# A change to a kernel

A Trainium2 kernel in Tile. Each change is traced through the code before it is run; then its result is given, and at the end why.

## The inputs

From the reference program:

~~~python
D_MODEL = 2048
BATCH = 1
SEQ = 256
DEPTH = 1
N_MEM = 256
HG_HEADS = 16
HG_KDIM = 128
HG_VDIM = 128
D_HG = HG_HEADS * HG_KDIM
D_HG_V = HG_HEADS * HG_VDIM
M2_HEADS = 32
M2_HEADDIM = 64
D_M2 = M2_HEADS * M2_HEADDIM
M2_GROUPS = 8
M2_DSTATE = 128
M2_CONV = 4
D_XBC = D_M2 + 2 * M2_GROUPS * M2_DSTATE
CHUNK = 64
XA_HEADS = 4
XA_HEADDIM = D_MODEL // XA_HEADS
D_FF = 5632
FFN_CONV = 3
NORM_EPS = 1e-6
M2_NORM_EPS = 1e-5
LB_FLOOR = 1e-30
IN_SPLITS = (D_HG, D_HG, D_HG_V, D_HG_V, D_M2, D_XBC, M2_HEADS, D_MODEL, D_MODEL)
N_IN = D_HG + D_HG + D_HG_V + D_HG_V + D_M2 + D_XBC + M2_HEADS + D_MODEL + D_MODEL
kernel_name = "hybrid_hgrn2_mamba2_gated_xattn_convglu"
_drawn_inputs = setup_inputs
def setup_inputs(seed: int = 0) -> dict:
    key = jax.random.key(seed)
    ks = jax.random.split(key, 32)
    L = DEPTH
    f32 = jnp.float32
    def nrm(k, shape, scale):
        return jax.random.normal(k, shape, f32) * scale
    dt0 = jnp.exp(jax.random.uniform(ks[8], (L, M2_HEADS), f32) * (math.log(0.1) - math.log(0.001))
                  + math.log(0.001))
    return {
        "x": nrm(ks[0], (BATCH, SEQ, D_MODEL), 1.0),
        "mem": nrm(ks[1], (BATCH, N_MEM, D_MODEL), 1.0),
        "mix_norm_g": 1.0 + nrm(ks[2], (L, D_MODEL), 0.02),
        "w_in": nrm(ks[3], (L, D_MODEL, N_IN), D_MODEL ** -0.5),
        "hg_lb_logits": 1.0 + nrm(ks[4], (L, D_HG), 0.3),
        "hg_norm_g": 1.0 + nrm(ks[5], (L, D_HG_V), 0.02),
        "m2_conv_w": nrm(ks[6], (L, M2_CONV, D_XBC), M2_CONV ** -0.5),
        "m2_conv_b": nrm(ks[7], (L, D_XBC), 0.02),
        "m2_dt_bias": dt0 + jnp.log(-jnp.expm1(-dt0)),
        "m2_A_log": jnp.log(jax.random.uniform(ks[9], (L, M2_HEADS), f32, 1.0, 16.0)),
        "m2_D": 1.0 + nrm(ks[10], (L, M2_HEADS), 0.1),
        "m2_norm_g": 1.0 + nrm(ks[11], (L, D_M2), 0.02),
        "w_branch_hg": nrm(ks[12], (L, D_HG_V, D_MODEL), D_HG_V ** -0.5),
        "w_branch_m2": nrm(ks[13], (L, D_M2, D_MODEL), D_M2 ** -0.5),
        "w_out": nrm(ks[14], (L, D_MODEL, D_MODEL), D_MODEL ** -0.5),
        "mem_norm_g": 1.0 + nrm(ks[15], (D_MODEL,), 0.02),
        "xa_norm_g": 1.0 + nrm(ks[16], (L, D_MODEL), 0.02),
        "xa_wq": nrm(ks[17], (L, D_MODEL, D_MODEL), D_MODEL ** -0.5),
        "xa_wkv": nrm(ks[18], (L, D_MODEL, 2 * D_MODEL), D_MODEL ** -0.5),
        "xa_wo": nrm(ks[19], (L, D_MODEL, D_MODEL), D_MODEL ** -0.5),
        "ffn_norm_g": 1.0 + nrm(ks[20], (L, D_MODEL), 0.02),
        "ffn_w_up": nrm(ks[21], (L, D_MODEL, 2 * D_FF), D_MODEL ** -0.5),
        "ffn_conv_w": nrm(ks[22], (L, FFN_CONV, D_FF), FFN_CONV ** -0.5),
        "ffn_conv_b": nrm(ks[23], (L, D_FF), 0.02),
        "ffn_w_down": nrm(ks[24], (L, D_FF, D_MODEL), D_FF ** -0.5),
        "final_norm_g": 1.0 + nrm(ks[25], (D_MODEL,), 0.02),
    }
def setup_inputs(seed=0):
    import zlib
    import numpy as np
    out = dict(_drawn_inputs(seed))
    spreads = {}
    factors = {'hg_norm_g': 5.746,
     'm2_conv_b': 4.096,
     'm2_norm_g': 6.069,
     'mem_norm_g': 8.0,
     'xa_norm_g': 8.0,
     'ffn_norm_g': 4.325,
     'ffn_conv_b': 6.233,
     'final_norm_g': 2.725}
    for name, (base, spread) in spreads.items():
        noise = np.random.default_rng([zlib.crc32(name.encode()), seed]).standard_normal(out[name].shape)
        drawn = base * np.exp(spread * noise) if base else spread * noise
        out[name] = __import__('jax').numpy.asarray(drawn.astype(out[name].dtype))
    for name, factor in factors.items():
        out[name] = (out[name] * factor).astype(out[name].dtype)
    return out
~~~

## The kernel

This version passes the check below.

~~~python
from contextlib import ExitStack
import numpy as np
import concourse.bass as bass
import concourse.tile as tile
from concourse import mybir
from concourse._compat import with_exitstack
F32 = mybir.dt.float32
F32R = mybir.dt.float32r
I32 = mybir.dt.int32
U8 = mybir.dt.uint8
AF = mybir.ActivationFunctionType
ALU = mybir.AluOpType
AX = mybir.AxisListType
PSUM = bass.MemoryType.PSUM
DRAM = bass.MemoryType.DRAM
P = 128
T = 256
D = 2048
KD = D // P
FF = 5632
KF = FF // P
FP = 4
FPK = KF // FP
HEADS = 16
GROUPS = 8
EPS = 1e-6
M2_EPS = 1e-5
LN2 = 0.6931471805599453
LEVELS = (1, 2, 4, 8, 16, 32, 64)
PCOLS = {}
_off = 0
for _n, _w in (("mem_g", KD), ("mix_g", KD), ("xa_g", KD), ("ffn_g", KD), ("fin_g", KD),
               ("hg_g", KD), ("m2_g", KD), ("lb", KD), ("m2_cw", 128), ("m2_cb", 32),
               ("m2_d", KD), ("f_cw", KF * 3), ("f_cb", KF), ("dtb", 1), ("alog", 1)):
    PCOLS[_n] = (_off, _w)
    _off += _w
NPAR = _off
SMALL = 5
B = 32
MASKW = SMALL * B
CONSTW = P + T + P + B
@with_exitstack
def hybrid_trunk(ctx, tc, xT, memT, par, cst, msk, w_ka, w_va, w_hg, w_hv, w_ghg, w_bhg, w_dt,
                 w_m2, w_gm2, w_bm2, w_out, w_q, w_o, w_up, w_dn, outT):
    nc = tc.nc
    V, S, G, PE = nc.vector, nc.scalar, nc.gpsimd, nc.tensor
    cp = ctx.enter_context(tc.tile_pool(name="cp", bufs=1))
    dp = ctx.enter_context(tc.tile_pool(name="dp", bufs=1, space=DRAM))
    big = ctx.enter_context(tc.tile_pool(name="big", bufs=1))
    wp = ctx.enter_context(tc.tile_pool(name="wp", bufs=3))
    pj = ctx.enter_context(tc.tile_pool(name="pj", bufs=4, space=PSUM))
    pl = ctx.enter_context(tc.tile_pool(name="pl", bufs=2, space=PSUM))
    pm_ = ctx.enter_context(tc.tile_pool(name="pmisc", bufs=2, space=PSUM))
    nc.scalar.preload_act_table_set("natural_log_exp_and_others")
    order = [w_ka[n] for n in range(KD)]
    for h in range(HEADS):
        if h % 4 == 0:
            order += [w_hv[h // 4, i] for i in range(4)]
        order += [w_hg[h, i] for i in range(3)]
    order += [w_dt[0]] + [w_m2[0, i] for i in range(6)]
    for n in range(KD):
        order += [w_ghg[n], w_bhg[n]]
    for g in range(1, GROUPS):
        order += [w_m2[g, i] for i in range(6)]
    NF = 3
    order += [w_gm2[n] for n in range(NF)]
    for n in range(KD):
        if n + NF < KD:
            order.append(w_gm2[n + NF])
        order.append(w_bm2[n])
    order += [w_out[n] for n in range(KD)]
    order += [w_q[n] for n in range(KD)]
    order += [w_va[g, i] for g in range(4) for i in range(4)]
    order += [w_o[n] for n in range(KD)]
    order += [w_up[c, i] for c in range(KF) for i in range(2)]
    order += [w_dn[n, i] for n in range(KD) for i in range(FP)]
    AHEAD = 2
    WB = 5
    ready = []
    state = {"issued": 0, "used": 0}
    def halves(w, c, d):
        raw, cols, parts = w
        half = (cols // 256) * 128
        a, b = (0, half) if c < half else (half, cols)
        if c == a:
            hi = wp.tile([P, 1024], F32R, name="hi", bufs=WB)
            lo = wp.tile([P, 1024], F32R, name="lo", bufs=WB)
            parts.append((a, b, hi, lo))
        _, _, hi, lo = parts[-1]
        S.copy(out=hi[:, c - a:d - a], in_=raw[:, c:d])
        V.tensor_tensor(out=lo[:, c - a:d - a], in0=raw[:, c:d],
                        in1=hi[:, c - a:d - a].bitcast(F32), op=ALU.subtract)
    def fetch():
        src = order[state["issued"]]
        state["issued"] += 1
        w = (wp.tile([P, 2048], F32, name="raw", bufs=3), src.shape[1], [])
        return src, w
    def issue():
        src, w = fetch()
        cols = w[1]
        nc.sync.dma_start(out=w[0][:, 0:cols], in_=src)
        half = (cols // 256) * 128
        halves(w, 0, half)
        halves(w, half, cols)
        ready.append(w[2])
    background = []
    def step():
        for gen in list(background):
            if next(gen, False) is False:
                background.remove(gen)
    def drain():
        while background:
            step()
    def weights():
        step()
        while state["issued"] < min(state["used"] + 1 + AHEAD, len(order)):
            issue()
        state["used"] += 1
        return viewer(ready.pop(0))
    def viewer(parts):
        def view(j, width):
            for a, b, hi, lo in parts:
                if a <= j * width < b:
                    o = j * width - a
                    return hi[:, o:o + width], lo[:, o:o + width]
        return view
    def mm_pair(ps, w, j, hl, first, last):
        wh, wl = w(j, P)
        if last:
            PE.matmul(ps[:, 0:T], lhsT=wl, rhs=hl[:, 0:T], start=False, stop=False)
            PE.matmul(ps, lhsT=wh, rhs=hl, start=first, stop=True)
        else:
            PE.matmul(ps, lhsT=wh, rhs=hl, start=first, stop=False)
            PE.matmul(ps[:, 0:T], lhsT=wl, rhs=hl[:, 0:T], start=False, stop=False)
    def project(hl):
        w = weights()
        ps = pj.tile([P, 512], F32, name="proj")
        for k in range(KD):
            mm_pair(ps, w, k, hl[:, k, :], k == 0, k == KD - 1)
        return ps
    def project_tok(hl):
        ps = [pj.tile([P, 512], F32, name="proj") for _ in range(2)]
        for i in range(4):
            w = weights()
            for j in range(4):
                k = 4 * i + j
                wh, wl = w(j, 512)
                for g in range(2):
                    x1 = hl[:, k, g * P:(g + 1) * P]
                    x2 = hl[:, k, T + g * P:T + (g + 1) * P]
                    PE.matmul(ps[g], lhsT=x1, rhs=wh, start=(k == 0), stop=False)
                    PE.matmul(ps[g], lhsT=x1, rhs=wl, start=False, stop=False)
                    PE.matmul(ps[g], lhsT=x2, rhs=wh, start=False, stop=(k == KD - 1))
        return ps
    def join(pool, ps, out):
        tmp = pool.tile([P, T], F32, name="jt", bufs=2)
        S.copy(out=tmp, in_=ps[:, T:2 * T])
        V.tensor_tensor(out=out, in0=ps[:, 0:T], in1=tmp, op=ALU.add)
    def join_add(pool, ps, res, out):
        tmp = pool.tile([P, T], F32, name="jt", bufs=2)
        V.tensor_tensor(out=out, in0=ps[:, 0:T], in1=res, op=ALU.add)
        S.copy(out=tmp, in_=ps[:, T:2 * T])
        V.tensor_tensor(out=out, in0=out, in1=tmp, op=ALU.add)
    def split_scaled(dst, src, g):
        S.activation(out=dst[:, 0:T], in_=src, func=AF.Copy, scale=g)
        V.scalar_tensor_tensor(out=dst[:, T:2 * T], in0=src, scalar=g, in1=dst[:, 0:T].bitcast(F32),
                               op0=ALU.mult, op1=ALU.subtract)
    def split(dst, src):
        S.copy(out=dst[:, 0:T], in_=src)
        V.tensor_tensor(out=dst[:, T:2 * T], in0=src, in1=dst[:, 0:T].bitcast(F32), op=ALU.subtract)
    def rsqrt(out, ps, scale, eps_t):
        S.activation(out=out, in_=ps, func=AF.Ln, bias=eps_t, scale=scale)
        S.activation(out=out, in_=out, func=AF.Exp, scale=-0.5)
    def sumsq(pool, acc, src, first):
        if first:
            S.activation(out=acc, in_=src, func=AF.Square)
        else:
            sq = pool.tile([P, T], F32, name="sq", bufs=2)
            S.activation(out=sq, in_=src, func=AF.Square)
            V.tensor_tensor(out=acc, in0=acc, in1=sq, op=ALU.add)
    def row_rsqrt(pool, out, acc):
        ps = pm_.tile([P, 512], F32, name="misc")
        PE.matmul(ps[:, 0:T], lhsT=ones, rhs=acc, start=True, stop=True)
        rsqrt(out, ps[:, 0:T], 1.0 / D, eps_t)
    def col_rsqrt(out, acc):
        ps = pm_.tile([P, 512], F32, name="misc")
        for g in range(2):
            PE.matmul(ps[:, g:g + 1], lhsT=acc[:, g * P:(g + 1) * P], rhs=ones[:, 0:1],
                      start=True, stop=True)
        rsqrt(out, ps[:, 0:2], 1.0 / D, eps_t)
    s1 = big.tile([P, KD, 512], F32R, name="s1")
    s2 = big.tile([P, KD, 512], F32R, name="s2")
    par_t = cp.tile([P, NPAR], F32, name="par_t")
    cst_t = cp.tile([P, CONSTW], F32, name="cst_t")
    msk_t = cp.tile([P, MASKW], U8, name="msk_t")
    ones = cp.tile([P, P], F32, name="ones")
    eps_t = cp.tile([P, 1], F32, name="eps_t")
    eps2_t = cp.tile([P, 1], F32, name="eps2_t")
    G.memset(ones, 1.0)
    G.memset(eps_t, EPS)
    G.memset(eps2_t, M2_EPS)
    def pc(name, i=0, n=1):
        o, _ = PCOLS[name]
        return par_t[:, o + i:o + i + n]
    eye = cst_t[:, 0:P]
    smask = cst_t[:, P:P + T]
    tri = cst_t[:, P + T:P + T + P]
    eyeb = cst_t[:, P + T + P:CONSTW]
    kT_d = dp.tile([P, KD, T], F32, name="kT_d")
    h2_d = dp.tile([P, KD, T], F32, name="h2_d")
    cum_d = dp.tile([32, T], F32, name="cum_d")
    r_mc = cp.tile([P, 2], F32, name="r_mc")
    with tc.tile_pool(name="st", bufs=1) as st:
        mraw = st.tile([P, KD, T], F32, name="mraw")
        xraw = st.tile([P, KD, T], F32, name="xraw")
        mski = st.tile([P, MASKW], I32, name="mski")
        macc = st.tile([P, T], F32, name="macc")
        xacc = st.tile([P, T], F32, name="xacc")
        r_mb = st.tile([P, T], F32, name="r_mb")
        r_xb = st.tile([P, T], F32, name="r_xb")
        nc.sync.dma_start(out=par_t[:, 0:8 * KD], in_=par[:, 0:8 * KD])
        first = [fetch() for _ in range(3)]
        pss = [pj.tile([P, 512], F32, name="proj") for _ in first]
        for q in range(4):
            nc.sync.dma_start(out=mraw[:, 4 * q:4 * q + 4, :], in_=memT[:, 4 * q:4 * q + 4, :])
            for src, w in first:
                nc.sync.dma_start(out=w[0][:, 512 * q:512 * q + 512],
                                  in_=src[:, 512 * q:512 * q + 512])
            for k in range(4 * q, 4 * q + 4):
                split_scaled(s1[:, k, :], mraw[:, k, :], pc("mem_g", k))
            for (_, w), ps in zip(first, pss):
                halves(w, 512 * q, 512 * q + 512)
                for k in range(4 * q, 4 * q + 4):
                    mm_pair(ps, viewer(w[2]), k, s1[:, k, :], k == 0, k == KD - 1)
        state["used"] = len(first)
        for n in range(KD):
            ps = pss[n] if n < len(pss) else project(s1)
            if n == 0:
                for k in range(KD):
                    sumsq(st, macc, mraw[:, k, :], k == 0)
                row_rsqrt(st, r_mb, macc)
                col_rsqrt(r_mc, macc)
            if n == 2:
                for i in range(2):
                    nc.sync.dma_start(out=xraw[:, 8 * i:8 * i + 8, :], in_=xT[:, 8 * i:8 * i + 8, :])
            if n == 3:
                nc.sync.dma_start(out=par_t[:, 8 * KD:NPAR], in_=par[:, 8 * KD:NPAR])
                nc.sync.dma_start(out=cst_t, in_=cst)
                nc.sync.dma_start(out=mski, in_=msk)
                for k in range(KD):
                    sumsq(st, xacc, xraw[:, k, :], k == 0)
                row_rsqrt(st, r_xb, xacc)
            if 4 <= n < 12:
                for k in (2 * n - 8, 2 * n - 7):
                    u = st.tile([P, T], F32, name="u", bufs=2)
                    V.scalar_tensor_tensor(out=u, in0=xraw[:, k, :], scalar=pc("mix_g", k),
                                           in1=r_xb, op0=ALU.mult, op1=ALU.mult)
                    split(s2[:, k, :], u)
            kt = st.tile([P, T], F32, name="kt", bufs=2)
            join(st, ps, kt)
            V.tensor_tensor(out=kt, in0=kt, in1=r_mb, op=ALU.mult)
            nc.sync.dma_start(out=kT_d[:, n, :], in_=kt)
        V.tensor_copy(out=msk_t, in_=mski)
        lb = st.tile([P, 4, KD], F32, name="lb")
        V.tensor_tensor(out=lb[:, 0], in0=pc("lb", 0, KD), in1=pc("lb", 0, KD), op=ALU.subtract)
        S.activation(out=lb[:, 0], in_=lb[:, 0], func=AF.Exp)
        V.reciprocal(out=lb[:, 1], in_=lb[:, 0])
        V.tensor_tensor(out=lb[:, 0], in0=lb[:, 0], in1=lb[:, 1], op=ALU.mult)
        V.tensor_tensor(out=lb[:, 1], in0=lb[:, 0], in1=lb[:, 0], op=ALU.subtract)
        qsc = cp.tile([P, KD], F32, name="qsc")
        V.tensor_scalar(out=qsc, in0=lb[:, 1], scalar1=-(P ** -0.5), scalar2=P ** -0.5,
                        op0=ALU.mult, op1=ALU.add)
        V.tensor_scalar(out=lb[:, 2], in0=lb[:, 1], scalar1=1e-30, scalar2=2.0 ** 60,
                        op0=ALU.max, op1=ALU.mult)
        S.activation(out=lb[:, 3], in_=lb[:, 2], func=AF.Ln)
        lnl = cp.tile([P, KD], F32, name="lnl")
        nlnl = cp.tile([P, KD], F32, name="nlnl")
        V.tensor_scalar(out=lnl, in0=lb[:, 3], scalar1=-60.0 * LN2, scalar2=None, op0=ALU.add)
        V.tensor_scalar(out=nlnl, in0=lnl, scalar1=-1.0, scalar2=None, op0=ALU.mult)
    pm = big.tile([P, KD, T], F32, name="h")
    mx = ctx.enter_context(ExitStack())
    mp = mx.enter_context(tc.tile_pool(name="mp", bufs=1))
    ab = [mp.tile([P, 3 * P], F32, name=f"a{i}") for i in range(2)]
    for a in ab:
        G.memset(a, 0.0)
    def softplus_neg_abs(x, w, absolute=False):
        if not absolute:
            S.activation(out=w, in_=x, func=AF.Abs)
            x = w
        S.activation(out=w, in_=x, func=AF.Exp, scale=-1.0)
        S.activation(out=w, in_=w, func=AF.Ln, bias=1.0)
    def free(t, off, dims):
        return bass.AP(t.tensor, t.offset + off, [list(t.ap[0])] + [list(d) for d in dims])
    vtok = {}
    def hg_project(h):
        if h % 4 == 0:
            ps = project_tok(s2)
            v = mp.tile([P, 2, 512], F32, name="vc", bufs=2)
            for g in range(2):
                S.copy(out=v[:, g, :], in_=ps[g])
            vtok["v"] = v
        v = vtok["v"]
        kq = mp.tile([P, 2, T], F32, name="kq", bufs=2)
        zz = mp.tile([P, 2, T], F32, name="sz", bufs=2)
        ps = project(s2)
        tmp = mp.tile([P, T], F32, name="jt", bufs=2)
        S.activation(out=tmp, in_=ps[:, T:2 * T], func=AF.Copy, scale=qsc[:, h:h + 1])
        V.scalar_tensor_tensor(out=kq[:, 1, :], in0=ps[:, 0:T], scalar=qsc[:, h:h + 1], in1=tmp,
                               op0=ALU.mult, op1=ALU.add)
        ps = project(s2)
        join(mp, ps, zz[:, 0, :])
        ps = project(s2)
        join(mp, ps, zz[:, 1, :])
        return kq, zz, v
    def hg_scan(h, kq, zz, v):
        hv = (h % 4) * P
        w = mp.tile([P, 3, T], F32, name="w", bufs=1)
        S.activation(out=w[:, 0:2, :], in_=zz, func=AF.Abs)
        S.activation(out=w[:, 2, :], in_=zz[:, 0, :], func=AF.Abs, bias=nlnl[:, h:h + 1])
        softplus_neg_abs(w, w, absolute=True)
        lf = mp.tile([P, T], F32, name="lf", bufs=1)
        V.tensor_scalar(out=lf, in0=zz[:, 0, :], scalar1=lnl[:, h:h + 1], scalar2=0.0,
                        op0=ALU.max, op1=ALU.min)
        V.tensor_tensor(out=lf, in0=lf, in1=w[:, 0, :], op=ALU.subtract)
        V.tensor_tensor(out=lf, in0=lf, in1=w[:, 2, :], op=ALU.add)
        bb = mp.tile([P, 2, T], F32, name="bb", bufs=1)
        V.tensor_tensor_scan(out=bb[:, 1, :], data0=smask, data1=lf, initial=0.0,
                             op0=ALU.mult, op1=ALU.add)
        S.mul(out=bb[:, 0, :], in_=bb[:, 1, :], mul=-1.0)
        t = mp.tile([P, T], F32, name="t", bufs=1)
        V.scalar_tensor_tensor(out=t, in0=zz[:, 0, :], scalar=0.0, in1=w[:, 0, :],
                               op0=ALU.max, op1=ALU.add)
        S.activation(out=kq[:, 0, :], in_=t, func=AF.Exp, scale=-1.0)
        so = mp.tile([P, T], F32, name="so", bufs=2)
        V.scalar_tensor_tensor(out=so, in0=zz[:, 1, :], scalar=0.0, in1=w[:, 1, :],
                               op0=ALU.min, op1=ALU.subtract)
        S.activation(out=so, in_=so, func=AF.Exp)
        l1 = mp.tile([P, P], F32, name="l1", bufs=1)
        S.activation(out=l1, in_=lf[:, 1:T:2], func=AF.Exp)
        e = [mp.tile([P, 3, T], F32, name=f"e{j}", bufs=1) for j in range(2)]
        lev = {hw: e[i // 3][:, i % 3, :] for i, hw in enumerate(LEVELS[1:])}
        for j in range(2):
            for hw in LEVELS[1 + 3 * j:4 + 3 * j]:
                nb = T // (2 * hw)
                V.tensor_tensor(out=lev[hw].rearrange("p (n c i) -> p n c i", c=2, i=hw),
                                in0=free(bb, 0, [(2 * hw, nb), (T + hw, 2), (1, hw)]),
                                in1=free(bb, hw - 1, [(2 * hw, nb), (T, 2), (0, hw)]),
                                op=ALU.subtract)
            S.activation(out=e[j], in_=e[j], func=AF.Exp)
        ec = mp.tile([P, T], F32, name="ec", bufs=1)
        S.activation(out=ec[:, 0:P], in_=bb[:, 0, 0:P], func=AF.Exp, bias=bb[:, 1, P - 1:P])
        S.activation(out=ec[:, P:T], in_=bb[:, 1, P:T], func=AF.Exp)
        yield True
        V.tensor_tensor(out=l1, in0=l1, in1=kq[:, 1, 1:T:2], op=ALU.mult)
        for hw in LEVELS[1:]:
            nb = T // (2 * hw)
            ev = lev[hw].rearrange("p (n c i) -> p n c i", c=2, i=hw)
            V.tensor_tensor(out=ev, in0=ev, in1=free(kq, 0, [(2 * hw, nb), (T + hw, 2), (1, hw)]),
                            op=ALU.mult)
        ecv = ec.rearrange("p (c i) -> p c i", c=2)
        V.tensor_tensor(out=ecv, in0=ecv, in1=free(kq, 0, [(T + P, 2), (1, P)]), op=ALU.mult)
        yield True
        a = ab[h % 2]
        lp = pl.tile([P, 512], F32, name="lev")
        for blk in range(P // B):
            rows = slice(blk * B, (blk + 1) * B)
            for g in range(2):
                t0 = g * P + blk * B
                k_ = kq[:, 0, t0:t0 + B]
                PE.matmul(lp[rows, g * B:(g + 1) * B], lhsT=k_, rhs=kq[:, 1, t0:t0 + B],
                          start=True, stop=True)
                PE.matmul(lp[rows, 2 * B + g * B // 2:2 * B + (g + 1) * B // 2], lhsT=k_,
                          rhs=l1[:, t0 // 2:(t0 + B) // 2], start=True, stop=True)
                for i, hw in enumerate(LEVELS[1:SMALL]):
                    o = 3 * B + (2 * i + g) * B
                    PE.matmul(lp[rows, o:o + B], lhsT=lev[hw][:, t0:t0 + B],
                              rhs=lev[hw][:, t0:t0 + B], start=True, stop=True)
        sm = mp.tile([P, 2, B], F32, name="sm", bufs=1)
        V.tensor_tensor(out=sm, in0=lp[:, 0:2 * B].rearrange("p (g t) -> p g t", g=2),
                        in1=free(eyeb, 0, [(0, 2), (1, B)]), op=ALU.mult)
        V.copy_predicated(out=sm[:, :, 1:B:2], mask=free(msk_t, 1, [(0, 2), (2, B // 2)]),
                          data=lp[:, 2 * B:3 * B].rearrange("p (g t) -> p g t", g=2))
        for i in range(1, SMALL):
            o = B + 2 * i * B
            V.copy_predicated(out=sm, mask=free(msk_t, i * B, [(0, 2), (1, B)]),
                              data=lp[:, o:o + 2 * B].rearrange("p (g t) -> p g t", g=2))
        yield True
        ps = pm_.tile([P, 512], F32, name="misc")
        for g in range(2):
            for s0 in (0, 2 * B):
                t0 = g * P + s0
                PE.matmul(ps[s0:s0 + B, g * B:(g + 1) * B], lhsT=lev[32][:, t0:t0 + B],
                          rhs=lev[32][:, t0 + B:t0 + 2 * B], start=True, stop=True)
            t0 = g * P
            PE.matmul(ps[0:2 * B, P + 2 * g * B:P + 2 * (g + 1) * B],
                      lhsT=lev[64][:, t0:t0 + 2 * B], rhs=lev[64][:, t0 + 2 * B:t0 + 4 * B],
                      start=True, stop=True)
        PE.matmul(ps[:, T:3 * P], lhsT=ec[:, 0:P], rhs=ec[:, P:T], start=True, stop=True)
        for blk in range(P // B):
            rows = slice(blk * B, (blk + 1) * B)
            V.tensor_copy(out=free(a[rows, :], blk * B, [(2 * P, 2), (1, B)]), in_=sm[rows])
        for s0 in (0, 2 * B):
            rows = slice(s0, s0 + B)
            V.tensor_copy(out=free(a[rows, :], s0 + B, [(2 * P, 2), (1, B)]),
                          in_=ps[rows, 0:2 * B].rearrange("p (g t) -> p g t", g=2))
        V.tensor_copy(out=free(a[0:2 * B, :], 2 * B, [(2 * P, 2), (1, 2 * B)]),
                      in_=ps[0:2 * B, P:T].rearrange("p (g t) -> p g t", g=2))
        S.copy(out=a[:, P:2 * P], in_=ps[:, T:3 * P])
        yield True
        ps = pm_.tile([P, 512], F32, name="misc")
        PE.matmul(ps[:, 0:T], lhsT=v[:, 0, hv:hv + P], rhs=a[:, 0:T], start=True, stop=False)
        PE.matmul(ps[:, P:T], lhsT=v[:, 1, hv:hv + P], rhs=a[:, T:3 * P], start=False, stop=True)
        V.tensor_tensor(out=so, in0=ps[:, 0:T], in1=so, op=ALU.mult)
        sq = mp.tile([P, T], F32, name="sq", bufs=2)
        S.activation(out=sq, in_=so, func=AF.Square)
        yield True
        ps = pm_.tile([P, 512], F32, name="misc")
        PE.matmul(ps[:, 0:T], lhsT=ones, rhs=sq, start=True, stop=True)
        r = mp.tile([P, T], F32, name="r", bufs=1)
        rsqrt(r, ps[:, 0:T], 1.0 / P, eps_t)
        V.scalar_tensor_tensor(out=so, in0=so, scalar=pc("hg_g", h), in1=r,
                               op0=ALU.mult, op1=ALU.mult)
        split(yh[:, h, :], so)
    yh = big.tile([P, KD, 512], F32R, name="s1")
    for h in range(HEADS):
        background.append(hg_scan(h, *hg_project(h)))
    dt_tok = cp.tile([P, 2, 32], F32, name="dt_tok")
    cum_tok = cp.tile([P, 2, 32], F32, name="cum_tok")
    def m2_dt():
        ps = project(s2)
        raw = mp.tile([P, T], F32, name="t", bufs=1)
        join(mp, ps, raw)
        V.tensor_scalar(out=raw[0:32], in0=raw[0:32], scalar1=pc("dtb")[0:32], scalar2=None,
                        op0=ALU.add)
        w = mp.tile([P, T], F32, name="lf", bufs=1)
        softplus_neg_abs(raw[0:32], w[0:32])
        V.scalar_tensor_tensor(out=raw[0:32], in0=raw[0:32], scalar=0.0, in1=w[0:32],
                               op0=ALU.max, op1=ALU.add)
        an = mp.tile([P, 1], F32, name="sq", bufs=2)
        S.activation(out=an[0:32], in_=pc("alog")[0:32], func=AF.Exp)
        V.tensor_scalar(out=w[0:32], in0=raw[0:32], scalar1=an[0:32], scalar2=-1.0,
                        op0=ALU.mult, op1=ALU.mult)
        one = mp.tile([P, T], F32, name="ec", bufs=1)
        V.memset(one[0:32], 1.0)
        cum = mp.tile([P, T], F32, name="so", bufs=2)
        V.tensor_tensor_scan(out=cum[0:32], data0=one[0:32], data1=w[0:32], initial=0.0,
                             op0=ALU.mult, op1=ALU.add)
        nc.sync.dma_start(out=cum_d, in_=cum[0:32])
        ps = pm_.tile([P, 512], F32, name="misc")
        for g in range(2):
            PE.transpose(ps[:, 32 * g:32 * g + 32], raw[0:32, g * P:(g + 1) * P], eye[0:32, 0:32])
            PE.transpose(ps[:, 64 + 32 * g:96 + 32 * g], cum[0:32, g * P:(g + 1) * P],
                         eye[0:32, 0:32])
        V.tensor_copy(out=dt_tok, in_=ps[:, 0:64].rearrange("p (g h) -> p g h", g=2))
        V.tensor_copy(out=cum_tok, in_=ps[:, 64:128].rearrange("p (g h) -> p g h", g=2))
    def m2_chunk(g, i):
        return 2 * g + i if i < 2 else (16 + g if i == 2 else 24 + g)
    def m2_project(g):
        sz = mp.tile([P, 6, T], F32, name="sz", bufs=2)
        cb = mp.tile([P, 4, T], F32, name="vc", bufs=2)
        nc.sync.dma_start(out=cb, in_=cum_d[4 * g:4 * g + 4, :].partition_broadcast(P))
        for i in range(4):
            c = m2_chunk(g, i)
            ps = project(s2)
            raw = mp.tile([P, T], F32, name="t", bufs=1)
            join(mp, ps, raw)
            o = sz[:, i, :]
            S.activation(out=o, in_=raw, func=AF.Identity, bias=pc("m2_cb", c),
                         scale=pc("m2_cw", 4 * c + 3))
            for s in range(1, 4):
                V.scalar_tensor_tensor(out=o[:, s:T], in0=raw[:, 0:T - s],
                                       scalar=pc("m2_cw", 4 * c + 3 - s), in1=o[:, s:T],
                                       op0=ALU.mult, op1=ALU.add)
        silu(sz[:, 0:4, :], 4)
        for i in range(4, 6):
            ps = project(s2)
            join(mp, ps, sz[:, i, :])
        return sz, cb
    def silu(x, n):
        w = mp.tile([P, 4, T], F32, name="w", bufs=1)[:, 0:n, :]
        softplus_neg_abs(x, w)
        V.scalar_tensor_tensor(out=w, in0=x, scalar=0.0, in1=w, op0=ALU.min, op1=ALU.subtract)
        S.activation(out=w, in_=w, func=AF.Exp)
        V.tensor_tensor(out=x, in0=x, in1=w, op=ALU.mult)
    def m2_scan(g, sz, cb):
        silu(sz[:, 4:6, :], 2)
        lm = [mp.tile([P, 2, 3 * P], F32, name=f"e{j}", bufs=1) for j in range(2)]
        for j in range(4):
            hd = 4 * g + j
            l = lm[j // 2][:, j % 2, :]
            V.tensor_scalar(out=l[:, 0:T], in0=cb[:, j, :], scalar1=cum_tok[:, 0, hd:hd + 1],
                            scalar2=0.0, op0=ALU.subtract, op1=ALU.min)
            V.tensor_scalar(out=l[:, T:3 * P], in0=cb[:, j, P:T],
                            scalar1=cum_tok[:, 1, hd:hd + 1], scalar2=0.0,
                            op0=ALU.subtract, op1=ALU.min)
        for j in range(2):
            S.activation(out=lm[j], in_=lm[j], func=AF.Exp)
        yield True
        bm, cm = sz[:, 2, :], sz[:, 3, :]
        ps = pm_.tile([P, 512], F32, name="misc")
        PE.matmul(ps[:, 0:T], lhsT=bm[:, 0:P], rhs=cm, start=True, stop=True)
        PE.matmul(ps[:, T:3 * P], lhsT=bm[:, P:T], rhs=cm[:, P:T], start=True, stop=True)
        cbm = ab[g % 2]
        own = [(2 * P, 2), (1, P)]
        V.tensor_tensor(out=free(cbm, 0, own), in0=free(ps, 0, own),
                        in1=free(tri, 0, [(0, 2), (1, P)]), op=ALU.mult)
        S.copy(out=cbm[:, P:T], in_=ps[:, P:T])
        for j in range(2):
            V.tensor_tensor(out=lm[j], in0=lm[j], in1=free(cbm, 0, [(0, 2), (1, 3 * P)]),
                            op=ALU.mult)
        tp = pl.tile([P, 512], F32, name="lev")
        for q in range(2):
            for i in range(2):
                PE.transpose(tp[:, q * T + i * P:q * T + (i + 1) * P],
                             sz[:, i, q * P:(q + 1) * P], eye)
        xd = mp.tile([P, 2, T], F32, name="bb", bufs=1)
        V.tensor_tensor(out=xd.rearrange("p q (h c) -> p q h c", c=64),
                        in0=tp.rearrange("p (q h c) -> p q h c", q=2, c=64),
                        in1=free(dt_tok, 4 * g, [(32, 2), (1, 4), (0, 64)]), op=ALU.mult)
        yield True
        yp = pm_.tile([P, 512], F32, name="misc")
        for j in range(4):
            rows = slice(64 * (j % 2), 64 * (j % 2) + 64)
            o = (j // 2) * T
            PE.matmul(yp[rows, o:o + T], lhsT=xd[:, 0, 64 * j:64 * j + 64], rhs=lm[j // 2][:, j % 2, 0:T],
                      start=True, stop=False)
            PE.matmul(yp[rows, o + P:o + T], lhsT=xd[:, 1, 64 * j:64 * j + 64],
                      rhs=lm[j // 2][:, j % 2, T:3 * P], start=False, stop=True)
        y = mp.tile([P, 2, T], F32, name="kq", bufs=2)
        for i in range(2):
            V.scalar_tensor_tensor(out=y[:, i, :], in0=sz[:, i, :], scalar=pc("m2_d", 2 * g + i),
                                   in1=yp[:, i * T:(i + 1) * T], op0=ALU.mult, op1=ALU.add)
        V.tensor_tensor(out=y, in0=y, in1=sz[:, 4:6, :], op=ALU.mult)
        sq = mp.tile([P, 2, T], F32, name="bb", bufs=1)
        S.activation(out=sq, in_=y, func=AF.Square)
        yield True
        ps = pm_.tile([P, 512], F32, name="misc")
        for i in range(2):
            PE.matmul(ps[:, 0:T], lhsT=ones, rhs=sq[:, i, :], start=(i == 0), stop=(i == 1))
        r = mp.tile([P, T], F32, name="r", bufs=1)
        rsqrt(r, ps[:, 0:T], 1.0 / T, eps2_t)
        for i in range(2):
            V.scalar_tensor_tensor(out=y[:, i, :], in0=y[:, i, :], scalar=pc("m2_g", 2 * g + i),
                                   in1=r, op0=ALU.mult, op1=ALU.mult)
            split(ym[:, 2 * g + i, :], y[:, i, :])
    def gate(pool_tag, bufs):
        ps = project(s2)
        z = mp.tile([P, T], F32, name="r", bufs=1)
        join(mp, ps, z)
        s = mp.tile([P, T], F32, name=pool_tag, bufs=bufs)
        softplus_neg_abs(z, s)
        V.scalar_tensor_tensor(out=s, in0=z, scalar=0.0, in1=s, op0=ALU.min, op1=ALU.subtract)
        S.activation(out=s, in_=s, func=AF.Exp)
        return s
    m2_dt()
    scan = m2_scan(0, *m2_project(0))
    for n in range(KD):
        sg = gate("gs", NF + 1)
        if n == KD - 2:
            background.append(scan)
        ps = project(yh)
        t = mp.tile([P, T], F32, name="t", bufs=1)
        join(mp, ps, t)
        V.tensor_tensor(out=pm[:, n, :], in0=t, in1=sg, op=ALU.mult)
    ym = big.tile([P, KD, 512], F32R, name="s1")
    for g in range(1, GROUPS):
        background.append(m2_scan(g, *m2_project(g)))
    sgs = [gate("gs", NF + 1) for n in range(NF)]
    for n in range(KD):
        if n + NF < KD:
            sgs.append(gate("gs", NF + 1))
        ps = project(ym)
        t = mp.tile([P, T], F32, name="t", bufs=1)
        join(mp, ps, t)
        V.tensor_tensor(out=t, in0=t, in1=sgs[n], op=ALU.mult)
        V.tensor_tensor(out=pm[:, n, :], in0=pm[:, n, :], in1=t, op=ALU.add)
    mg = big.tile([P, KD, 512], F32R, name="s2")
    for n in range(KD):
        split(mg[:, n, :], pm[:, n, :])
    drain()
    mx.close()
    xp = ctx.enter_context(ExitStack())
    ap = xp.enter_context(tc.tile_pool(name="ap", bufs=1))
    h1 = big.tile([P, KD, T], F32, name="h")
    u2 = big.tile([P, KD, 512], F32R, name="s1")
    acc = ap.tile([P, T], F32, name="acc", bufs=2)
    kT = ap.tile([P, KD, T], F32, name="kT")
    nc.sync.dma_start(out=kT, in_=kT_d)
    for n in range(KD):
        if n % 2 == 0:
            xr = ap.tile([P, 2, T], F32, name="xr", bufs=2)
            nc.sync.dma_start(out=xr, in_=xT[:, n:n + 2, :])
        ps = project(mg)
        join_add(ap, ps, xr[:, n % 2, :], h1[:, n, :])
        split_scaled(u2[:, n, :], h1[:, n, :], pc("xa_g", n))
        sumsq(ap, acc, h1[:, n, :], n == 0)
    r_qc = ap.tile([P, 2], F32, name="r_qc")
    col_rsqrt(r_qc, acc)
    qs_c = ap.tile([P, 2], F32, name="qs_c")
    V.tensor_scalar(out=qs_c, in0=r_qc, scalar1=512.0 ** -0.5, scalar2=None, op0=ALU.mult)
    m2s = big.tile([P, KD, 512], F32R, name="s2")
    pTs = []
    def attend(h, qT):
        yield True
        prs = []
        for g in range(2):
            ps = pm_.tile([P, 512], F32, name="misc")
            for c in range(4):
                PE.matmul(ps[:, 0:T], lhsT=qT[:, c, g * P:(g + 1) * P], rhs=kT[:, 4 * h + c, :],
                          start=(c == 0), stop=(c == 3))
            mxv = ap.tile([P, 4], F32, name="mxv", bufs=2)
            V.tensor_reduce(out=mxv[:, 0:1], in_=ps[:, 0:T], axis=AX.X, op=ALU.max)
            V.tensor_scalar(out=mxv[:, 1:2], in0=mxv[:, 0:1], scalar1=qs_c[:, g:g + 1],
                            scalar2=-1.0, op0=ALU.mult, op1=ALU.mult)
            pr = ap.tile([P, T], F32, name="pr", bufs=2)
            S.activation(out=pr, in_=ps[:, 0:T], func=AF.Exp, bias=mxv[:, 1:2],
                         scale=qs_c[:, g:g + 1], accum_out=mxv[:, 2:3])
            V.reciprocal(out=mxv[:, 3:4], in_=mxv[:, 2:3])
            V.tensor_scalar(out=pr, in0=pr, scalar1=mxv[:, 3:4], scalar2=None, op0=ALU.mult)
            prs.append(pr)
        yield True
        pT = ap.tile([P, 2, T], F32, name="pT", bufs=4)
        for g in range(2):
            tp = pl.tile([P, 512], F32, name="lev")
            for m in range(2):
                PE.transpose(tp[:, m * P:(m + 1) * P], prs[g][:, m * P:(m + 1) * P], eye)
            S.copy(out=pT[:, :, g * P:(g + 1) * P], in_=tp[:, 0:T].rearrange("p (m t) -> p m t", m=2))
        pTs.append(pT)
    def weigh(h, v):
        for c in range(4):
            ps = pm_.tile([P, 512], F32, name="misc")
            for m in range(2):
                PE.matmul(ps[:, 0:T], lhsT=v[:, m, c * P:(c + 1) * P], rhs=pTs[h][:, m, :],
                          start=(m == 0), stop=(m == 1))
            o = ap.tile([P, T], F32, name="o", bufs=2)
            V.tensor_copy(out=o, in_=ps[:, 0:T])
            split(oh[:, 4 * h + c, :], o)
            if c == 1:
                yield True
    for h in range(4):
        qT = ap.tile([P, 4, T], F32, name="qT", bufs=2)
        for c in range(4):
            k = 4 * h + c
            if c % 2 == 0:
                mr = ap.tile([P, 2, T], F32, name="xr", bufs=2)
                nc.sync.dma_start(out=mr, in_=memT[:, k:k + 2, :])
            ps = project(u2)
            join(ap, ps, qT[:, c, :])
            split_scaled(m2s[:, k, :], mr[:, c % 2, :], pc("mem_g", k))
        background.append(attend(h, qT))
    oh = big.tile([P, KD, 512], F32R, name="s1")
    for h in range(4):
        ps = project_tok(m2s)
        v = ap.tile([P, 2, 512], F32, name="va", bufs=2)
        for g in range(2):
            S.activation(out=v[:, g, :], in_=ps[g], func=AF.Copy, scale=r_mc[:, g:g + 1])
        background.append(weigh(h, v))
    drain()
    u3 = big.tile([P, KD, 512], F32R, name="s2")
    acc = ap.tile([P, T], F32, name="acc", bufs=2)
    for n in range(KD):
        ps = project(oh)
        join_add(ap, ps, h1[:, n, :], h1[:, n, :])
        nc.sync.dma_start(out=h2_d[:, n, :], in_=h1[:, n, :])
        split_scaled(u3[:, n, :], h1[:, n, :], pc("ffn_g", n))
        sumsq(ap, acc, h1[:, n, :], n == 0)
    r_f = cp.tile([P, T], F32, name="r_f")
    row_rsqrt(ap, r_f, acc)
    xp.close()
    fp = ctx.enter_context(tc.tile_pool(name="fp", bufs=1))
    ha = fp.tile([P, KF - 24, 512], F32R, name="ha")
    hb = big.tile([P, 8, 512], F32R, name="h")
    hc = big.tile([P, KD, 512], F32R, name="s1")
    hid = [ha[:, i, :] for i in range(KF - 24)] + [hc[:, i, :] for i in range(KD)] \
        + [hb[:, i, :] for i in range(8)]
    for c in range(KF):
        ps = project(u3)
        g = fp.tile([P, T], F32, name="g", bufs=1)
        join(fp, ps, g)
        V.tensor_tensor(out=g, in0=g, in1=r_f, op=ALU.mult)
        gc = fp.tile([P, T], F32, name="gc", bufs=2)
        S.activation(out=gc, in_=g, func=AF.Identity, bias=pc("f_cb", c), scale=pc("f_cw", 3 * c + 2))
        for s in range(1, 3):
            V.scalar_tensor_tensor(out=gc[:, s:T], in0=g[:, 0:T - s],
                                   scalar=pc("f_cw", 3 * c + 2 - s), in1=gc[:, s:T],
                                   op0=ALU.mult, op1=ALU.add)
        S.activation(out=gc, in_=gc, func=AF.Gelu)
        V.tensor_tensor(out=gc, in0=gc, in1=r_f, op=ALU.mult)
        ps = project(u3)
        up = fp.tile([P, T], F32, name="up", bufs=1)
        join(fp, ps, up)
        V.tensor_tensor(out=gc, in0=gc, in1=up, op=ALU.mult)
        split(hid[c], gc)
    h3 = big.tile([P, KD, T], F32, name="s2")
    acc = fp.tile([P, T], F32, name="acc")
    for n in range(KD):
        if n == KD // 2:
            nc.scalar.preload_act_table_set("natural_log_exp_and_others")
        hr = fp.tile([P, T], F32, name="hr", bufs=2)
        nc.sync.dma_start(out=hr, in_=h2_d[:, n, :])
        ps = pj.tile([P, 512], F32, name="proj")
        for i in range(FP):
            w = weights()
            for j in range(FPK):
                k = i * FPK + j
                mm_pair(ps, w, j, hid[k], k == 0, k == KF - 1)
        t = fp.tile([P, T], F32, name="gc", bufs=2)
        join_add(fp, ps, hr, t)
        sumsq(fp, acc, t, n == 0)
        S.activation(out=h3[:, n, :], in_=t, func=AF.Copy, scale=pc("fin_g", n))
    row_rsqrt(fp, r_f, acc)
    n = 0
    for i, m in enumerate((1, 1, 2, 2, 2, 2, 2, 2, 2)):
        V.tensor_tensor(out=h3[:, n:n + m, :], in0=h3[:, n:n + m, :],
                        in1=free(r_f, 0, [(0, m), (1, T)]), op=ALU.mult)
        (nc.sync, nc.scalar)[i % 2].dma_start(out=outT[:, n:n + m, :], in_=h3[:, n:n + m, :])
        n += m
def _cols(w):
    k, n = w.shape
    return np.ascontiguousarray(
        w.reshape(k // P, P, n // P, P).transpose(2, 1, 0, 3)).reshape(n // P, P, k)
def _toks(w):
    k, n = w.shape
    return np.ascontiguousarray(
        w.reshape(4, k // (4 * P), P, n // 512, 512).transpose(3, 0, 2, 1, 4)
    ).reshape(n // 512, 4, P, 2048)
def _vec(v):
    return np.asarray(v).reshape(-1, P).T
def _tokens(x):
    return np.ascontiguousarray(np.asarray(x).reshape(T, KD, P).transpose(2, 1, 0))
def _layout(inp):
    f = np.float32
    w_in = inp["w_in"][0]
    cut = lambda a, n: w_in[:, a:a + n]
    hg = np.stack([_cols(cut(0, 2048)), _cols(cut(2048, 2048)), _cols(cut(6144, 2048))], 1)
    z = _cols(cut(8192, 2048)).reshape(GROUPS, 2, P, 2048)
    xs = _cols(cut(10240, 2048)).reshape(GROUPS, 2, P, 2048)
    b = _cols(cut(12288, 1024))[:, None]
    c = _cols(cut(13312, 1024))[:, None]
    dt = np.zeros((D, P), f)
    dt[:, :32] = cut(14336, 32)
    wkv = inp["xa_wkv"][0]
    up = _cols(inp["ffn_w_up"][0])
    dn = inp["ffn_w_down"][0].reshape(FP, FPK, P, KD, P).transpose(3, 0, 2, 1, 4)
    par = np.zeros((P, NPAR), f)
    def put(name, a):
        o, w = PCOLS[name]
        par[:a.shape[0], o:o + w] = a
    put("mix_g", _vec(inp["mix_norm_g"][0]))
    put("mem_g", _vec(inp["mem_norm_g"]))
    put("xa_g", _vec(inp["xa_norm_g"][0]))
    put("ffn_g", _vec(inp["ffn_norm_g"][0]))
    put("fin_g", _vec(inp["final_norm_g"]))
    put("hg_g", _vec(inp["hg_norm_g"][0]))
    put("m2_g", _vec(inp["m2_norm_g"][0]))
    put("lb", _vec(inp["hg_lb_logits"][0]))
    put("m2_cw", inp["m2_conv_w"][0].T.reshape(32, P, 4).transpose(1, 0, 2).reshape(P, 128))
    put("m2_cb", _vec(inp["m2_conv_b"][0]))
    put("m2_d", _vec(np.repeat(inp["m2_D"][0], 64)))
    put("f_cw", inp["ffn_conv_w"][0].T.reshape(KF, P, 3).transpose(1, 0, 2).reshape(P, KF * 3))
    put("f_cb", _vec(inp["ffn_conv_b"][0]))
    put("dtb", inp["m2_dt_bias"][0].reshape(32, 1))
    put("alog", inp["m2_A_log"][0].reshape(32, 1))
    i = np.arange(P)
    cst = np.zeros((P, CONSTW), f)
    cst[:, 0:P] = np.eye(P, dtype=f)
    cst[:, P:P + T] = 1.0
    cst[:, P + P] = 0.0
    tri = (i[:, None] <= i[None, :]).astype(f)
    cst[:, P + T:P + T + P] = tri
    cst[:, P + T + P:] = np.tile(np.eye(B, dtype=f), (P // B, 1))
    s, t = (i % B)[:, None], np.arange(B)[None, :]
    msk = np.concatenate([(s // (2 * w) == t // (2 * w)) & (s % (2 * w) < w) & (t % (2 * w) >= w)
                          for w in LEVELS[:SMALL]], 1).astype(np.int32)
    return {
        "xT": _tokens(inp["x"]), "memT": _tokens(inp["mem"]), "par": par, "cst": cst, "msk": msk,
        "w_ka": _cols(wkv[:, :D]), "w_va": _toks(wkv[:, D:]),
        "w_hg": hg, "w_hv": _toks(cut(4096, 2048)), "w_ghg": _cols(cut(14368, 2048)),
        "w_bhg": _cols(inp["w_branch_hg"][0]), "w_dt": _cols(dt),
        "w_m2": np.concatenate([xs, b, c, z], 1), "w_gm2": _cols(cut(16416, 2048)),
        "w_bm2": _cols(inp["w_branch_m2"][0]), "w_out": _cols(inp["w_out"][0]),
        "w_q": _cols(inp["xa_wq"][0]), "w_o": _cols(inp["xa_wo"][0]),
        "w_up": np.stack([up[:KF], up[KF:]], 1),
        "w_dn": np.ascontiguousarray(dn).reshape(KD, FP, P, FPK * P),
    }
def kernel(**inputs):
    import concourse.bacc as _bacc
    from concourse.bass_utils import run_bass_kernel_spmd as _run
    arrays = _layout({k: np.asarray(v) for k, v in inputs.items()})
    nc = _bacc.Bacc("TRN2", target_bir_lowering=False, num_devices=1)
    args, feed = [], {}
    for name, a in arrays.items():
        feed[f"in_{name}"] = np.ascontiguousarray(a)
        args.append(nc.dram_tensor(f"in_{name}", a.shape, mybir.dt.from_np(a.dtype),
                                   kind="ExternalInput").ap())
    out = nc.dram_tensor("outT", (P, KD, T), F32, kind="ExternalOutput").ap()
    with tile.TileContext(nc) as tc:
        hybrid_trunk(tc, *args, out)
    r = _run(nc, [feed], core_ids=[0])
    return np.asarray(r.results[0]["outT"]).transpose(2, 1, 0).reshape(1, T, D)
~~~

## The check

Each version is built for the chip and then run in the instruction-level simulator with its race detector on. The run must end, and the outputs must be finite and agree with the reference within bounds. A version can fail by a data race, a semaphore race, a deadlock, NaN or inf, wrong values, a read of memory that it has not written, or a refusal by the build. The simulator fills memory that was never written with NaN and refuses most reads of bytes that still belong to an earlier tile. Tile gives a tile its slot at its first write; tiles of one tag take their slots in the order in which the code first writes them, while other ready work may be reordered; a deadlock over slots is found when the kernel is built.

## Change 1, to the kernel above

~~~diff
--- before.py
+++ after.py
@@ -90,10 +90,10 @@
         S.copy(out=hi[:, c - a:d - a], in_=raw[:, c:d])
         V.tensor_tensor(out=lo[:, c - a:d - a], in0=raw[:, c:d],
                         in1=hi[:, c - a:d - a].bitcast(F32), op=ALU.subtract)
-    def fetch():
+    def fetch(pool=wp, name="raw", bufs=3):
         src = order[state["issued"]]
         state["issued"] += 1
-        w = (wp.tile([P, 2048], F32, name="raw", bufs=3), src.shape[1], [])
+        w = (pool.tile([P, 2048], F32, name=name, bufs=bufs), src.shape[1], [])
         return src, w
     def issue():
         src, w = fetch()
@@ -111,10 +111,12 @@
     def drain():
         while background:
             step()
+    def prefetch(ahead):
+        while state["issued"] < min(state["used"] + ahead, len(order)):
+            issue()
     def weights():
         step()
-        while state["issued"] < min(state["used"] + 1 + AHEAD, len(order)):
-            issue()
+        prefetch(1 + AHEAD)
         state["used"] += 1
         return viewer(ready.pop(0))
     def viewer(parts):
@@ -132,6 +134,11 @@
         else:
             PE.matmul(ps, lhsT=wh, rhs=hl, start=first, stop=False)
             PE.matmul(ps[:, 0:T], lhsT=wl, rhs=hl[:, 0:T], start=False, stop=False)
+    def mm_three(ps, w, j, hl, first, last):
+        wh, wl = w(j, P)
+        PE.matmul(ps[:, 0:T], lhsT=wh, rhs=hl[:, 0:T], start=first, stop=False)
+        PE.matmul(ps[:, 0:T], lhsT=wh, rhs=hl[:, T:2 * T], start=False, stop=False)
+        PE.matmul(ps[:, 0:T], lhsT=wl, rhs=hl[:, 0:T], start=False, stop=last)
     def project(hl):
         w = weights()
         ps = pj.tile([P, 512], F32, name="proj")
@@ -212,14 +219,14 @@
     r_mc = cp.tile([P, 2], F32, name="r_mc")
     with tc.tile_pool(name="st", bufs=1) as st:
         mraw = st.tile([P, KD, T], F32, name="mraw")
-        xraw = st.tile([P, KD, T], F32, name="xraw")
+        xraw = big.tile([P, KD, T], F32, name="h")
         mski = st.tile([P, MASKW], I32, name="mski")
         macc = st.tile([P, T], F32, name="macc")
         xacc = st.tile([P, T], F32, name="xacc")
         r_mb = st.tile([P, T], F32, name="r_mb")
         r_xb = st.tile([P, T], F32, name="r_xb")
         nc.sync.dma_start(out=par_t[:, 0:8 * KD], in_=par[:, 0:8 * KD])
-        first = [fetch() for _ in range(3)]
+        first = [fetch(st, "raw0", 3) for _ in range(3)]
         pss = [pj.tile([P, 512], F32, name="proj") for _ in first]
         for q in range(4):
             nc.sync.dma_start(out=mraw[:, 4 * q:4 * q + 4, :], in_=memT[:, 4 * q:4 * q + 4, :])
@@ -233,6 +240,7 @@
                 for k in range(4 * q, 4 * q + 4):
                     mm_pair(ps, viewer(w[2]), k, s1[:, k, :], k == 0, k == KD - 1)
         state["used"] = len(first)
+        prefetch(AHEAD)
         for n in range(KD):
             ps = pss[n] if n < len(pss) else project(s1)
             if n == 0:
@@ -240,18 +248,19 @@
                     sumsq(st, macc, mraw[:, k, :], k == 0)
                 row_rsqrt(st, r_mb, macc)
                 col_rsqrt(r_mc, macc)
-            if n == 2:
+            if n == 3:
                 for i in range(2):
                     nc.sync.dma_start(out=xraw[:, 8 * i:8 * i + 8, :], in_=xT[:, 8 * i:8 * i + 8, :])
             if n == 3:
                 nc.sync.dma_start(out=par_t[:, 8 * KD:NPAR], in_=par[:, 8 * KD:NPAR])
                 nc.sync.dma_start(out=cst_t, in_=cst)
                 nc.sync.dma_start(out=mski, in_=msk)
+            if n == 4:
                 for k in range(KD):
                     sumsq(st, xacc, xraw[:, k, :], k == 0)
                 row_rsqrt(st, r_xb, xacc)
-            if 4 <= n < 12:
-                for k in (2 * n - 8, 2 * n - 7):
+            if 5 <= n < 13:
+                for k in (2 * n - 10, 2 * n - 9):
                     u = st.tile([P, T], F32, name="u", bufs=2)
                     V.scalar_tensor_tensor(out=u, in0=xraw[:, k, :], scalar=pc("mix_g", k),
                                            in1=r_xb, op0=ALU.mult, op1=ALU.mult)
@@ -694,8 +703,7 @@
     h3 = big.tile([P, KD, T], F32, name="s2")
     acc = fp.tile([P, T], F32, name="acc")
     for n in range(KD):
-        if n == KD // 2:
-            nc.scalar.preload_act_table_set("natural_log_exp_and_others")
+        last = n == KD - 1
         hr = fp.tile([P, T], F32, name="hr", bufs=2)
         nc.sync.dma_start(out=hr, in_=h2_d[:, n, :])
         ps = pj.tile([P, 512], F32, name="proj")
@@ -703,12 +711,29 @@
             w = weights()
             for j in range(FPK):
                 k = i * FPK + j
-                mm_pair(ps, w, j, hid[k], k == 0, k == KF - 1)
+                if last:
+                    mm_three(ps, w, j, hid[k], k == 0, k == KF - 1)
+                else:
+                    mm_pair(ps, w, j, hid[k], k == 0, k == KF - 1)
         t = fp.tile([P, T], F32, name="gc", bufs=2)
-        join_add(fp, ps, hr, t)
-        sumsq(fp, acc, t, n == 0)
-        S.activation(out=h3[:, n, :], in_=t, func=AF.Copy, scale=pc("fin_g", n))
-    row_rsqrt(fp, r_f, acc)
+        if last:
+            V.tensor_tensor(out=t, in0=ps[:, 0:T], in1=hr, op=ALU.add)
+        else:
+            join_add(fp, ps, hr, t)
+        if n == 1:
+            with tc.tile_critical():
+                nc.scalar.preload_act_table_set("natural_log_exp_and_others")
+                sumsq(fp, acc, t, False)
+        elif not last:
+            sumsq(fp, acc, t, n == 0)
+        else:
+            sq = fp.tile([P, T], F32, name="sq", bufs=2)
+            S.activation(out=sq, in_=t, func=AF.Square)
+        V.tensor_scalar(out=h3[:, n, :], in0=t, scalar1=pc("fin_g", n), scalar2=None, op0=ALU.mult)
+    ps = pm_.tile([P, 512], F32, name="misc")
+    PE.matmul(ps[:, 0:T], lhsT=ones, rhs=acc, start=True, stop=False)
+    PE.matmul(ps[:, 0:T], lhsT=ones, rhs=sq, start=False, stop=True)
+    rsqrt(r_f, ps[:, 0:T], 1.0 / D, eps_t)
     n = 0
     for i, m in enumerate((1, 1, 2, 2, 2, 2, 2, 2, 2)):
         V.tensor_tensor(out=h3[:, n:n + m, :], in0=h3[:, n:n + m, :],
~~~

### Trace

**1. The hunks, in order.**
- `fetch` takes pool, name and bufs; the defaults stay `wp`, "raw", 3.
- `prefetch(ahead)` is split out of `weights`, which calls `prefetch(1 + AHEAD)`.
- `mm_three`: three matmuls, all into `ps[:, 0:T]`.
- `xraw` moves from `st` to `big`, tag "h".
- The first three raw weights come from `st`, tag "raw0", 3 slots.
- `prefetch(AHEAD)` follows the first block and touches tags "raw", "hi", "lo".
- The `xraw` load moves to n=3, its sums to n=4, the `s2` splits to n=5..12.
- Down projection: the preload moves into a `tile_critical` at n=1; n=15 uses `mm_three`, one add and its own `sq`; `h3` is written by VectorE; the row sum becomes two matmuls.

**2. Space.** Per partition, `st` loses `xraw` (16×256×4 = 16 KiB) and gains "raw0" (3×8 = 24 KiB), so +8 KiB. Tag "h" is 16 KiB already (`pm`).
- `big`: 32+32+16 = 80 KiB. `wp`: 24+20+20 = 64 KiB.
- `cp`: NPAR = 8×16+128+32+16+16... recounted as 128+128+32+16+132+44+2 = 482 columns, 1928 B; `cst_t` 544×4 = 2176 B; `ones` 512 B; `r_f` 1024 B; the small tiles add under 1.5 KiB. About 7 KiB.
- `st`: 16 (`mraw`) + 24 + 0.6 + 4 + 8 ("sq", "u", "kt", "jt", 2 KiB each) + 0.3 = about 53 KiB.

The total is about 204 KiB against about 208, within 5 KiB, so in bytes: 81920 + 65536 + `cp` + `st`.
- `st` = 16384+24576+640+4096+8192+256 = 54144.
- `cp` = 1928+2176+160+512+8+8+192+512+1024 = 6520, or about 6800 with padding.
- Sum: about 208400, against 208×1024 = 212992. It fits with about 4.5 KiB spare.

As a cross-check, `fp` holds `ha` 40960 + g 1024 + jt 2048 + gc 2048 + up 1024 + acc 1024 + hr 2048 + sq 2048 = 52224 in the passing code, 1920 B below the new `st`. The allocator's exact limit is not printed, so a small risk stays.

**3. Does `prefetch(AHEAD)` starve the "hi"/"lo" slots (WB = 5)?** In the first block each of three weights takes one hi/lo pair at c=0 and another at c=1024: six tiles per tag. The sixth needs the first released, whose readers are the subtracts in `halves` (for "hi") and the matmuls k=0..7 of weight 0, written earlier in the code. With used=3, `prefetch(2)` issues weights 3 and 4: tiles 7..10.
- Tiles 7 and 8 reuse the slots of tiles 2 and 3, tiles 9 and 10 those of 4 and 5, all read only in the first block.
- At n=3 `weights` issues up to min(3+3) = 6: weight 5, tiles 11 and 12. Tile 11 needs tile 6 free. Tile 12 needs tile 7, read by the matmuls of n=3, which need only tiles 7, 8, `s1` and a fourth "proj" slot (bufs=4).

Those copies come earlier in the code than the matmuls, but the scheduler gives tile 12 its slot only once tile 7 is released, and tile 7's readers do not depend on tile 12. No cycle forms. `ready` holds 3, 4, 5 and pops 3 first, so the weight order is kept.

**4. `xraw` under tag "h" (one slot).** It is written by the two DMAs at n=3, covering k=0..7 and 8..15. It is read at n=4 by `sumsq` and at n=5..12. The next "h" tile is `pm`, first written by `V.tensor_tensor(out=pm[:, n, :], ...)` far later; that write depends on `s2`, which depends on the last reads of `xraw`. The slot is free by then.

**5. Shifted indices.** n=5 gives k=0,1; n=8 gives 6,7; n=12 gives 14,15. All sixteen `s2[:, k, :]` are written before `project_tok(s2)`. `r_xb` is written at n=4, before its first read at n=5, and `mix_g` lies in the first `par_t` load.

**6. `mm_three` at n=15.** `hid[k]` holds hi in 0:T and lo in T:2T. The sum is wh·hi + wh·lo + wl·hi, the same three terms that `join_add` gathers from both halves. `start=True` occurs once, at k=0, and the first matmul writes all 256 columns; the other 131 accumulate. Columns T:2T are never written, and `V.tensor_tensor(out=t, in0=ps[:, 0:T], in1=hr)` does not read them. That instruction has one PSUM input, which the Trainium skill's page "PSUM — Partial Sum Buffer" gives as the limit for VectorE.

**7. The final sum.** `acc` collects n=0 (first), n=1 (critical) and n=2..14. The name `sq` in the outer function is bound only at n=15, since `sumsq` has its own local. ones·acc with start, then ones·sq without, adds all sixteen squares. `h3[:, n, :]` is an fp32 tile written with a [P,1] fp32 pointer scalar from SBUF, which is legal on VectorE.

**8. The removed preload.** It carried no data wait. `Ln` and `Exp` in the last `rsqrt` need the set loaded after the last `Gelu`. The preload at n=1 sits with a `sumsq` that reads `t` of n=1, which depends on all 44 `hid` and so on every `Gelu`. The placement is sound.

**9. Inside `tile_critical`.** The block holds, in order:
- the preload on ScalarE;
- `S.activation(out=sq, in_=src, func=AF.Square)`, which writes a fresh "sq" tile;
- `V.tensor_tensor(out=acc, in0=acc, in1=sq, op=ALU.add)`, which reads it on VectorE.

What orders the VectorE read after the ScalarE write? A critical section is scheduled as one atomic unit and exists for custom synchronization: Tile orders the unit against outside work, and the waits within are the author's. No `then_inc` or `wait_ge` appears in the block or in `sumsq`. The Trainium skill's page "Trainium Architecture — The Big Picture" states that engines run in parallel and synchronize only through semaphores. VectorE can therefore begin the add at entry, while ScalarE is still loading a table, about 1.3 µs by the Trainium skill's page "ScalarE: Activation LUTs". The write and the read of `sq`, [128, 256] fp32, are unordered.

This is also the first "sq" tile of `fp`, because n=0 takes the `first` branch. An early read meets bytes not yet written under that name. The builder's handling of critical sections is not printed.

**10. Weighing.** Steps 3 to 8 close. The space margin of step 2 and the tile allocation inside the critical block leave some chance of a build refusal, which would come first but is not shown by the printed lines. The missing wait of step 9 is present on every schedule. It can be reported as a race or as a read of unwritten or stale bytes; with the race detector on, the cross-engine pair on `sq` at n=1 should most likely be reported as a data race.

Verdict before the run: it fails with a data race (chance of passing: 22 in 100).

### Result

The version read memory that it had not written, or went out of bounds.

~~~text
RuntimeError: Attempt to read data for sbuf tensor sq_20454 (id: 2869) accessed memory that's potentially conflicting with
  - va_14708 (line 663, id: 2039)
~~~

## Trying a fix

Step 9 of the trace found this fault: the refused `sq_20454` is likely the "sq" tile of the critical block, read by the VectorE add before ScalarE's Square; its bytes still counted as `va_14708`. Only the preload and Square belong inside; outside, Tile orders the add.

~~~diff
--- before.py
+++ after.py
@@ -722,7 +722,9 @@
             join_add(fp, ps, hr, t)
         if n == 1:
+            sq = fp.tile([P, T], F32, name="sq", bufs=2)
             with tc.tile_critical():
                 nc.scalar.preload_act_table_set("natural_log_exp_and_others")
-                sumsq(fp, acc, t, False)
+                S.activation(out=sq, in_=t, func=AF.Square)
+            V.tensor_tensor(out=acc, in0=acc, in1=sq, op=ALU.add)
         elif not last:
             sumsq(fp, acc, t, n == 0)
~~~

Both instructions left in the block run on ScalarE, so no wait between engines is missing inside it. The add now depends on the critical unit through `sq` and should get its semaphore. Tile count, shape and tag stay the same, so space does not change. The build passed before, which lowers the allocation risk; a fault in the last row sum, hidden by the first stop, remains possible but unlikely. Chance of passing: 86 in 100.

The patched version passed the check.

The patched version passed, so the row sum that the first stop could have hidden raises nothing either; it was not run on a chip. The patch cures the fault: the add still uses the same `sq`, and now Tile orders it after the Square. It gives up only the add's place in the atomic unit; the preload stays at n=1. No other `tile_critical` block is printed, so no second place needs mending.

## Why change 1 failed

Tile supplies the waits between engines for instructions outside a critical section; inside one they are the author's, as both runs bear out. Before the change every `sumsq` call stood outside such a block, so the add waited for its Square. On a chip, where engines synchronize only through semaphores, stale values could enter `acc` and give a wrong `r_f` (not run).

The trace in hindsight. Step 9 reached the cause, down to "An early read meets bytes not yet written under that name." Step 10 kept that report as possible ("a read of unwritten or stale bytes") but ranked it second: "the cross-engine pair on `sq` at n=1 should most likely be reported as a data race." It did not ask which access executes first.

Step 9 already held the answer. The Square sits behind the preload, while the add has nothing inside the block to wait for, so the read can come first. At that moment `sq` has no write to pair with, and the check refuses a read of bytes owned by an earlier tile. `xp.close()` shortly before `fp` opens showed that such an owner was likely.

The byte sums of step 2 recount correctly (54144, 6520, 52224). The space risk it named did not occur: the failing version built, and the patched version adds no tag. Step 2 cross-checked against `fp` alone; by the same count `mp` in the passing code holds 55040 B, more than the new `st`, which was stronger evidence that the space suffices.

To carry over. When instructions are moved into `tc.tile_critical()`, expand any helper call and check every two accesses of one SBUF tile, at least one of them a write, for a wait or an explicit drain that orders them. If the unguarded read can run first and the tile's bytes last belonged to an earlier tile, expect a refused read of that tile's bytes rather than a reported race.
